# A change to a kernel

A Trainium2 kernel in raw Bass. Each change is traced through the code before it is run; then its result is given, and at the end why.

## The inputs

From the reference program:

~~~python
D_MODEL = 1024
BATCH = 1
SEQ = 256
DEPTH = 1
CTX_LEN = 256
GRID_W = 64
N_MIXERS = 2
EPS = 1e-6
N_MOD = 6
HG_EXPAND = 128
HG_HEADS = D_MODEL // HG_EXPAND
HG_DV = D_MODEL // HG_HEADS
HG_CHUNK = 64
N_HG_PROJ = 5
POOL_WINDOWS = (2, 4, 8, 16)
POOL_GROUPS = len(POOL_WINDOWS)
POOL_GDIM = D_MODEL // POOL_GROUPS
N_EXPERTS = 16
N_EXPERT_GROUPS = 4
EXPERTS_PER_GROUP = N_EXPERTS // N_EXPERT_GROUPS
TOP_K = 2
D_EXPERT = 256
DEPTH_2 = 4
CHUNK = 64
N_MIXERS_2 = 3
N_RET = (DEPTH_2 + 2) // 3
N_CONV = (DEPTH_2 + 1) // 3
N_SB = DEPTH_2 // 3
RET_HEADS = 4
RET_DK = D_MODEL // RET_HEADS
RET_DV = 2 * D_MODEL // RET_HEADS
ROPE_BASE = 10000.0
CONV_WIDTH = 31
SB_HEADS = 16
SB_DH = D_MODEL // SB_HEADS
SB_BLOCK = 128
D_FF = 4 * D_MODEL
_drawn_inputs = setup_inputs
def setup_inputs(seed=0):
    out = dict(first_inputs(seed))
    for name, value in second_inputs(seed + 1).items():
        if name != "x":
            out[name + "_2"] = value
    return out
def setup_inputs(seed=0):
    import zlib
    import numpy as np
    out = dict(_drawn_inputs(seed))
    spreads = {}
    factors = {'ctx': 3.501,
     'c_ctx': 4.236,
     'hg_lb_fwd': 2.786,
     'hg_lb_bwd': 2.729,
     'ret_q_norm_2': 3.88,
     'ret_k_norm_2': 3.925,
     'ret_gn_w_2': 4.004,
     'ret_gn_b_2': 7.964,
     'conv_pw1_b_2': 8.0,
     'conv_dw_b_2': 5.817,
     'conv_ln_w_2': 5.491,
     'conv_ln_b_2': 8.0,
     'conv_pw2_b_2': 7.091,
     'sb_q_norm_2': 8.0,
     'sb_k_norm_2': 26.847,
     'final_norm_2': 8.208}
    for name, (base, spread) in spreads.items():
        noise = np.random.default_rng([zlib.crc32(name.encode()), seed]).standard_normal(out[name].shape)
        drawn = base * np.exp(spread * noise) if base else spread * noise
        out[name] = __import__('jax').numpy.asarray(drawn.astype(out[name].dtype))
    for name, factor in factors.items():
        out[name] = (out[name] * factor).astype(out[name].dtype)
    return out
~~~

## The kernel

This version passes the check below. Parts that the changes do not touch are left out, as marked.

~~~python
from contextlib import ExitStack
import concourse.bass as bass
from concourse import mybir
F32 = mybir.dt.float32
F32R = mybir.dt.float32r
I32 = mybir.dt.int32
ALU = mybir.AluOpType
ACT = mybir.ActivationFunctionType
AX = mybir.AxisListType.X
MUL, ADD, SUB = ALU.mult, ALU.add, ALU.subtract
# ... lines 11 to 16 stand in the diff
C_END = 1792
C_RET, C_COS, C_SIN, C_SB, C_LT, C_MOE = 1792, 3328, 3584, 3840, 4224, 4240
C_ALL = 5016
# ... lines 20 to 42 left out
    def at(self, *event):
        return self.sem, self.table[event] if self.counted else 1
    def last(self):
        return self.sem, self.n
class Landed:
# ... lines 48 to 52 left out
    def all(self, n):
        return self.sem, 16 * n
class Banks:
# ... lines 56 to 58 left out
    def hold(self, pe, bank, *use):
        for name, value in self.freed.get(self.now.get(bank), ()):
            pe.wait_ge(self.signals[name].sem, value)
        self.now[bank] = use
        self.place[use] = bank
        return bank
# ... lines 65 to 68 left out
    def of(self, *use):
        return self.place.get(use, 0)
    def free(self, use, *signals):
        self.freed[use] = [(s.name, s.n) for s in signals]
RING, SIDE = (4, 5, 6, 7), (1, 2, 3)
# ... lines 74 to 153 left out
def build(nc, I, out, table):
    with ExitStack() as ctx:
        sem = lambda n: ctx.enter_context(nc.semaphore(n))
        sb = lambda n, s, d=F32: ctx.enter_context(nc.sbuf_tensor(n, s, d))
# ... lines 158 to 162 left out
        prj, trn, mm = signal("pe_project"), signal("pe_transpose"), signal("pe_product")
        whi_, ahi, aps, act = signal("act_weight_hi"), signal("act_hi"), signal("act_evacuate"), signal("act_other")
        wlv, vlo, vps, xr, vec = (signal("dve_weight_lo"), signal("dve_lo"), signal("dve_evacuate"),
# ... lines 166 to 171 left out
        xin, consts = (Landed(sem(n)) for n in ("x_landed", "consts_landed"))
# ... lines 173 to 177 left out
        banks = Banks(signals, table.setdefault("place", {}), table.setdefault("freed", {}))
        bank = [ctx.enter_context(nc.psum_tensor(f"bank{i}", [128, 512], F32)) for i in range(8)]
        X = [sb(f"X{i}", [128, D])[:, :] for i in range(2)]
# ... lines 181 to 185 left out
        CST = sb("CST", [128, C_END])
        PRM = sb("PRM", [128, 548])
        SM = sb("SM", [128, 256])
# ... lines 189 to 192 left out
        RWB = sb("RWB", [128, 144])
        ar = lambda o, n: ARENA[:, o:o + n]
        ident, ones = CST[:, C_ID:C_ID + 128], CST[:, C_ONE:C_ONE + 128]
        quads = CST[:, C_SEL:C_SEL + 32]
# ... lines 197 to 214 left out
        col, pt, at = {}, [], 0
# ... lines 216 to 226 left out
        HX, HC = [h[:, :, 0:256] for h in H16], [h[:, :, 256:512] for h in H16]
# ... lines 228 to 232 left out
        FT, FTC = eight(ar(2048, 2048)), eight(ar(4096, 2048))
# ... lines 234 to 236 left out
        MODT = SM[:, 80:144].rearrange("p (v t) -> p v t", t=16)
        slot = {0: 0, 1: 1, 3: 2, 4: 3}
        MRS = [G1B[:, 0:512], G2B[:, 512:1024]]
        MS = SM[:, 224:256]
        CSR = G2B[:, 0:256]
        sh1 = MODT[:, 0, :].rearrange("p (t v) -> p v t", v=2)
        sh2 = MODT[:, 2, :].rearrange("p (t v) -> p v t", v=2)[:, 0, :]
# ... lines 244 to 264 left out
        PG = [ar(4352 + 640 * i, 640) for i in range(2)]
        PT = [YH[:, 1024 + 256 * b:1280 + 256 * b] for b in range(4)] + [YL[:, 1024:1280]]
        PLACES = ((4,), (0, 1), (2, 3))
        FTB = ar(2048, 1024)
# ... lines 269 to 273 left out
        sg, sel, rk, wts = z(0, 32), z(32, 32), z(64, 32), z(96, 32)
        cc1, cc2 = z(128, 128), z(256, 128)
        gs, gr, gx, cnt, tot = z(384, 8), z(392, 8), z(400, 8), z(408, 8), z(424, 4)
# ... lines 277 to 283 stand in the diff
        def y_of(b, h):
            if h == 0:
                return YB0
# ... lines 287 to 289 left out
        HW = H16[0]
        HF = [HW[:, :, 0:256], HW[:, :, 256:512]]
# ... lines 292 to 296 left out
        RQK = [ar(2048 * s, 2048).rearrange("p (h m n) -> p h m n", h=4, m=2) for s in range(2)]
# ... lines 298 to 304 left out
        QG = [two(ar(11008, 512)), two(ar(13056, 512))]
# ... lines 306 to 339 left out
        INTO = {stage: HF if stage[0] == "ffn" else H8 for stage in CLOSE}
        gain_of = lambda stage, k: prm(GAIN[stage][0], GAIN[stage][1] + k)
        low_ready = lambda stage, q: (plo if q % 2 and stage not in CLOSE else vlo).at("n", stage, q)
        def load_rows(queue, k, landed):
            r, dst = 0, pt[k][0]
            for what, n in PARAMS[k]:
                ap = I[what]
                if what == "conv_dw_w_2":
                    src = ap.rearrange("o w (t p) -> (o w t) p", p=128)[124 * (k - 4):124 * (k - 3), :]
                    queue.dma_start(dst[r:r + n, :], src).then_inc(*landed())
                elif what in ("sb_q_norm_2", "sb_k_norm_2"):
                    queue.dma_start(dst[r:r + 1, 0:64], ap).then_inc(*landed())
                    queue.dma_start(dst[r:r + 1, 64:128], ap).then_inc(*landed())
                elif len(ap.shape) == 1:
                    queue.dma_start(dst[r:r + n, :], ap.rearrange("(t p) -> t p", p=128)).then_inc(*landed())
# ... lines 355 to 358 left out
        def sync_program(sp):
            state, moe = {}, base["moe"]
            def load(i):
                if i >= len(items):
                    return
                src, nk, nn = items[i]
# ... lines 365 to 367 left out
                if moe + 47 <= i < moe + 60 and i != moe + 49:
                    src = src(state["group"])
                if held[i] is not None:
                    sp.wait_ge(*wlow(held[i]))
                elif i < NR:
                    sp.wait_ge(*prj.at("mod_rows", MOD_FIRST[i // 2]))
# ... lines 374 to 382 left out
            def load_mod(n):
# ... lines 384 to 394 left out
                src = I["w_mod"][0][512 * half:512 * half + 512, 512 * c:512 * c + 512]
# ... lines 396 to 466 left out
        def tensor_program(pe):
            state = {"next": 0, "late": 0}
            def take():
                i = state["next"]
                state["next"] += 1
                nk = items[i][1]
                pe.wait_ge(*wlow(i))
                return i, [w[i % NS][:, :].rearrange("p (k n) -> p k n", k=nk) for w in (whi, wlo)]
# ... lines 475 to 478 left out
            def proj_b(use, acts=None, n=256, ready=None, group=RING, between=None):
                a = acts or H8
                bs = [banks.next(pe, group, "b", use, m) for m in range(n // 256)]
                i, w = take()
                if ready in CLOSE:
                    for q in range(4):
# ... lines 485 to 493 left out
                        pe.wait_ge(*vlo.at("n", ready, q))
                        for k in (2 * q, 2 * q + 1):
                            for m in range(2):
                                ps, c = bank[bs[0]][:, 256 * m:256 * m + 256], slice(128 * m, 128 * m + 128)
                                x = pe.matmul(ps, w[0][:, k, c], a[1][:, k, 0:n], start=False, stop=k == 7,
                                              skip_group_check=True)
# ... lines 500 to 514 left out
            def proj_w(use, ready=None):
                bs = [banks.next(pe, RING, "b", use, m) for m in range(2)]
                i, w = take()
                for k in range(8):
                    if ready is not None and k % 2 == 0:
                        if k == 2 and ready in CLOSE:
                            turned(ready, 1)
# ... lines 522 to 534 stand in the diff
            def proj_a(stage, acts, k0, begin, end):
                i, w = take()
                for h in range(2):
                    for m in range(2):
                        q = 2 * m + h
                        if begin:
                            banks.hold(pe, q, "acc", stage, q)
# ... lines 542 to 555 left out
            def columns(k, last=None):
                b = banks.next(pe, RING, "columns", k)
                for g in range(k, (last or k) + 1):
                    src, n, off = pt[g]
                    x = pe.transpose(bank[b][:, off - pt[k][2]:off - pt[k][2] + n], src[0:n, :], ident[0:n, 0:n])
                x.then_inc(*trn("columns", last or k))
            def rms_rows(stage):
                banks.hold(pe, 0, "rms", stage)
                pe.wait_ge(*vec.at("rstd", stage))
                for i in range(2):
                    x = pe.matmul(bank[0][:, 128 * i:128 * i + 128], ST[:, 8 + i:9 + i].to_broadcast([128, 128]), ident,
                                  start=True, stop=True)
                x.then_inc(*mm("rms", stage))
            def turned(stage, half):
                before = PREVIOUS[stage]
                for q in (2 * half, 2 * half + 1):
# ... lines 572 to 582 left out
                    x.then_inc(*trn("norm", stage, q))
            def norm(stage, xs, before=None, late=False, apart=()):
                for q in range(4):
                    if before is not None:
                        pe.wait_ge(*xr.at("x", before, q // 2))
                        pe.wait_ge(*xr.at("x", before, 2 + q // 2))
                    if q < len(apart):
                        b = banks.hold(pe, apart[q], "norm", stage, q)
                    else:
                        b = banks.next(pe, RING, "norm", stage, q)
                    for m in range(2):
                        for i in range(2):
                            k = 2 * q + m
                            x = pe.transpose(bank[b][:, 256 * m + 128 * i:256 * m + 128 * i + 128],
                                             xs[i][:, 128 * k:128 * k + 128], ident)
                    x.then_inc(*trn("norm", stage, q))
                if not late:
                    rms_rows(stage)
            def mod_rows(j):
                c = MOD_FIRST[j]
                b = banks.next(pe, SIDE, "mod_rows", c)
                if j == 0:
                    pe.wait_ge(*act.at("silu"))
                for k in range(8):
                    if k % 4 == 0:
                        pe.wait_ge(s_modf[2 * j + k // 4], 16)
                    w, t = MFIRST[2 * j + k // 4][:, 512 * (k % 4):512 * (k % 4) + 512], 32 * (k % 4)
                    x = pe.matmul(bank[b][t:t + 32, :], CSR[:, 32 * k:32 * k + 32], w, start=k < 4,
                                  stop=k >= 4)
                x.then_inc(*prj("mod_rows", c))
            def mod_cols(j):
                c = MOD_FIRST[j]
                b = banks.next(pe, SIDE, "mod_cols", c)
                pe.wait_ge(*act.at("mod_rows", c))
# ... lines 617 to 630 left out
            def warm(count):
                b = banks.next(pe, RING, "warm", count)
                pe.wait_ge(*vec.at("zeros"))
                for _ in range(count):
                    x = pe.matmul(bank[b][:, 0:256], HXX[:, 0:128], HXX[:, 0:256], start=True, stop=True)
                x.then_inc(*mm("warm", count))
                banks.free(("warm", count), mm)
            def unit_scores(u):
# ... lines 639 to 648 left out
                for h in range(2):
                    b = banks.hold(pe, 2 + h, "kdt", u, h)
                    for i in range(4):
                        src = (kd2[:, h, 0:128], kd2[:, h, 128:256], tmp[:, h, 256:384], tmp[:, h, 384:512])[i]
                        x = pe.transpose(bank[b][:, 128 * i:128 * i + 128], src, ident)
                    x.then_inc(*trn("kdt", u, h))
            def unit_state(u):
# ... lines 656 to 659 left out
                bs = [banks.hold(pe, 1 + h, "state", u, h) for h in range(2)]
# ... lines 661 to 713 left out
            def shifts():
                b = banks.next(pe, RING, "shifts")
                pe.wait_ge(*router.all(3))
                pe.wait_ge(*vps.at("mod_cols", 7))
                for k in range(8):
                    x = pe.matmul(bank[b][:, 0:16], sh2[:, k:k + 1].to_broadcast([128, 128]), rw[:, k, :], start=k == 0,
                                  stop=k == 7)
                x.then_inc(*mm("shifts"))
            def hgrn():
                warm(5)
                pe.wait_ge(*first.all(3))
                columns(0)
                warm(3)
                mod_rows(0)
# ... lines 728 to 742 stand in the diff
                    if j == 0:
                        pe.wait_ge(*cin.all(2))
                        norm("hg_c", XC, late=True, apart=SIDE)
                        rms_rows("hg_c")
                    if j == 1:
                        pe.wait_ge(*rows.all(17))
                        columns(2, 5)
                pe.wait_ge(*vlo.at("n", "hg_c", 3))
                for c in range(2):
                    for half in range(2):
# ... lines 753 to 762 left out
                        pe.wait_ge(*consts.all(1))
# ... lines 764 to 790 left out
                for j in range(4):
                    pe.wait_ge(*vlo.at("hg_y", j))
                    proj_a("hg", Y8, 2 * j, j == 0, j == 3)
                    if j == 0:
                        spread(2)
                        sums(3)
# ... lines 797 to 802 stand in the diff
                        bk = (0, 2)[c - 10]
                        if k == 0:
                            banks.hold(pe, bk, "mod_rows", c)
# ... lines 806 to 808 left out
                        x = pe.matmul(bank[bk][t:t + 32, :], cs[:, k, 0:1].to_broadcast([128, 32]), w, start=k < 4,
# ... lines 810 to 813 left out
                def mod_spread(c):
                    banks.hold(pe, 3, "mod_cols", c)
                    pe.wait_ge(*act.at("mod_rows", c))
                    rows = (G1B[:, 512:1024], G1B[:, 0:512])[c - 10]
                    pe.matmul(bank[3][:, :], quads[:, 0:1].to_broadcast([128, 128]), rows, start=True, stop=True).then_inc(
                        *trn("mod_cols", c))
                def gathered(b, piece, bk):
                    if b == 1:
                        pe.wait_ge(*vec.at("places", 1))
                    banks.hold(pe, bk, "gather", b, piece)
                    for k in range(4 * piece, 4 * piece + 4):
                        c = slice(128 * k, 128 * k + 128)
                        for i in range(2):
                            p = PG[i][:, 128 * b:128 * b + 128]
                            o = bank[bk][:, 128 * (k % 4):128 * (k % 4) + 128]
                            x = pe.matmul(o, X[i][:, c], p, start=i == 0, stop=i == 1)
                    x.then_inc(*mm("gather", b, piece))
                def places(r):
                    banks.hold(pe, 3, "places", r)
                    for b in PLACES[r]:
                        for i in range(2):
                            x = pe.transpose(bank[3][:, 256 * (b % 2) + 128 * i:256 * (b % 2) + 128 * i + 128],
                                             PL[i][:, 128 * b:128 * b + 128], ident)
# ... lines 837 to 845 left out
                def hidden(n, half):
# ... lines 847 to 849 left out
                    if n % 4 == 0:
                        pe.wait_ge(*vlo.at("h", b, half))
# ... lines 852 to 858 left out
                def turn(n):
                    bk = 1 if n < 19 else 6
# ... lines 861 to 865 left out
                def down(n):
                    b, j = divmod(n, 4)
                    pe.wait_ge(*vlo.at("moe_at", n))
# ... lines 869 to 883 left out
                def scatter(b, h):
# ... lines 885 to 888 left out
                    for part in range(2):
                        if part:
                            pe.wait_ge(*vlo.at("moe_y", b, h))
# ... lines 892 to 901 left out
                for q in range(4):
# ... lines 903 to 905 left out
                    for m in range(2):
                        for i in range(2):
                            k = 2 * q + m
                            x = pe.transpose(bank[b][:, 256 * m + 128 * i:256 * m + 128 * i + 128],
                                             X[i][:, 128 * k:128 * k + 128], ident)
                    x.then_inc(*trn("norm", "moe", q))
                    if q == 1:
                        mod_late(4)
                banks.hold(pe, 7, "router")
                pe.wait_ge(*vec.at("rws"))
# ... lines 916 to 929 stand in the diff
                g = [gr[:, 4 * i:4 * i + 4] for i in range(2)]
                pe.matmul(bank[3][:, 0:4], UT, g[0], start=True, stop=True)
                pe.matmul(bank[3][:, 4:8], ones, g[0], start=True, stop=False)
# ... lines 933 to 938 stand in the diff
                pe.wait_ge(*vec.at("chosen"))
                banks.hold(pe, 3, "weights")
                weights_of(0, 0).then_inc(*mm("weights"))
                for n in range(21):
                    b = n // 4
                    if n < 20:
# ... lines 945 to 965 left out
            def ffn(i):
                st = ("ffn", i)
                for j in range(17):
                    if j < 16:
                        proj_w((st, j), ready=st if j == 0 else None)
                    if j:
                        pe.wait_ge(*vlo.at(st, "y", j - 1))
                        proj_a(st, Y8, 2 * ((j - 1) % 4), j == 1, j == 16)
                        prj.also("y_free", st, j - 1)
            def ret(i):
# ... lines 976 to 996 left out
                for h in range(5):
# ... lines 998 to 1019 left out
                    if h:
                        pe.wait_ge(*vlo.at(st, h - 1, 0))
# ... lines 1022 to 1037 left out
            def conv():
# ... lines 1039 to 1044 left out
                bs = banks.next(pe, RING, "ln_sum")
# ... lines 1046 to 1180 left out
        def scalar_program(ac):
            state = {"next": 0}
            def split(i):
                if i >= len(items):
                    return
                ac.wait_ge(s_ld[place[i]], 16 * had[i])
                if i >= NS:
                    ac.wait_ge(*prj.at("item", i - NS))
                ac.copy(whi[i % NS][:, :], raw[place[i]][:, :]).then_inc(*whi_("w", i))
            def take(count=1):
                for _ in range(count):
                    state["next"] += 1
                    split(state["next"] + NS - 2)
# ... lines 1194 to 1200 left out
            def rstd(stage):
                ac.wait_ge(*vec.at("mean2", stage))
                ac.activation(ST[:, 12:14], ST[:, 10:12], ACT.Sqrt, bias=eps, scale=1.0 / D).then_inc(*act("rms", stage))
            def norm(stage, dst, shifted=False, late=False, ft=FT):
                if not late:
                    rstd(stage)
                for q in range(4):
                    ac.wait_ge(*(vec if shifted else vps).at("ft", stage, q))
                    ac.copy(dst[0][:, 2 * q:2 * q + 2, :], ft[:, 2 * q:2 * q + 2, :]).then_inc(*ahi("n", stage, q))
# ... lines 1210 to 1214 left out
            def seam(stage):
# ... lines 1216 to 1218 left out
                def high_part(q):
                    b = banks.of("norm", then, q)
                    ac.wait_ge(*trn.at("norm", then, q))
# ... lines 1222 to 1264 left out
            def hgrn():
# ... lines 1266 to 1275 left out
                def mod_out(j):
                    c = MOD_FIRST[j]
                    ac.wait_ge(*prj.at("mod_rows", c))
                    if j >= 2:
                        ac.wait_ge(*trn.at("mod_cols", MOD_FIRST[j - 2]))
                    b = banks.of("mod_rows", c)
                    ac.copy(MRS[j % 2], bank[b][:, :]).then_inc(*act("mod_rows", c))
                    banks.free(("mod_rows", c), act)
                def normed(q):
                    ac.wait_ge(*vec.at("ft", "hg_x", q))
                    ac.copy(HX[0][:, 2 * q:2 * q + 2, :], FT[:, 2 * q:2 * q + 2, :]).then_inc(*ahi("n", "hg_x", q))
                for d in range(2):
# ... lines 1288 to 1306 stand in the diff
                split(2)
                for j in range(4):
                    take()
                    if j == 0:
                        norm("hg_c", HC, shifted=True, late=True, ft=FTC)
# ... lines 1312 to 1315 left out
                for c in range(2):
# ... lines 1317 to 1319 left out
                    for m in (1, 3):
                        ac.copy(VT[:, m, 512 * c:512 * c + 512], bank[m][:, :]).then_inc(*aps("v", c, m))
# ... lines 1322 to 1341 left out
                def high(p):
                    s = slice(2 * p, 2 * p + 2)
                    ac.wait_ge(*vec.at("hg_y", p))
                    ac.copy(Y8[0][:, s, :], QO[:, s, :]).then_inc(*ahi("hg_y", p))
                for u in range(8):
                    ac.wait_ge(*trn.at("kdt", u, 0))
                    b = banks.of("kdt", u, 0)
                    ac.copy(KDT[:, 0, :, :], bank[b][:, :]).then_inc(*aps("kdt", u))
# ... lines 1350 to 1378 left out
            def moe():
                def mod_rows(c):
                    ac.wait_ge(*mm.at("mod_late", c, 1))
                    ac.copy((G1B[:, 512:1024], G1B[:, 0:512])[c - 10], bank[(0, 2)[c - 10]][:, :]).then_inc(
                        *act("mod_rows", c))
                    banks.free(("mod_rows", c), act)
                def modulated(b, piece):
                    bk = banks.of("gather", b, piece)
# ... lines 1387 to 1399 stand in the diff
                    ac.wait_ge(*prj.at("moe_y", b, h))
                    if b and h == 0:
                        ac.wait_ge(*mm.at("scatter", b - 1, 0))
                    if b == 4 and h:
                        ac.wait_ge(*mm.at("scatter", 0, 1))
                    ac.copy(y_of(b, h)[0], bank[4 + h][:, :]).then_inc(*ahi("moe_y", b, h))
# ... lines 1406 to 1409 left out
                def rows_out(q):
                    b = banks.of("norm", "moe", q)
                    ac.wait_ge(*trn.at("norm", "moe", q))
                    ac.copy(FT[:, 2 * q:2 * q + 2, :], bank[b][:, :]).then_inc(*aps("ft", "moe", q))
                    banks.free(("norm", "moe", q), aps)
                square(0)
                square(2)
                rows_out(0)
                rows_out(1)
# ... lines 1419 to 1432 stand in the diff
                    b = n // 4
                    if 0 < n < 20:
                        take()
                    if n:
                        bk = banks.of("moe_turn", n - 1)
# ... lines 1438 to 1440 left out
                        ac.copy(AT_[(n - 1) % 2][0], bank[bk][:, 0:256]).then_inc(*ahi("moe_at", n - 1))
# ... lines 1442 to 1450 left out
                    if n in (1, 4, 5):
                        r = (1, 4, 5).index(n)
                        ac.wait_ge(*trn.at("places", r))
                        for y in PLACES[r]:
                            ac.copy(PT[y], bank[3][:, 256 * (y % 2):256 * (y % 2) + 256]).then_inc(*aps("places", r))
# ... lines 1456 to 1473 left out
            def ffn(i):
                st = ("ffn", i)
                for j in range(17):
                    if j < 16:
# ... lines 1478 to 1481 left out
                        for m in range(2):
                            b = banks.of("b", (st, j), m)
                            ac.copy(TL[j % 2][:, m, :], bank[b][:, 256:512]).then_inc(*aps("low", st, j))
# ... lines 1485 to 1487 left out
                        ac.copy(yslot(j)[0], TU[j % 2]).then_inc(*ahi(st, "y", j))
# ... lines 1489 to 1693 left out
        def vector_program(ve):
            state = {"next": 0}
            def split(i):
                if i < len(items):
                    ve.wait_ge(*whi_.at("w", i))
                    ve.tensor_tensor(wlo[i % NS][:, :], raw[place[i]][:, :], f32(whi[i % NS][:, :]), SUB).then_inc(
                        *wlv("w", i))
            def take(count=1):
                for _ in range(count):
                    state["next"] += 1
                    split(state["next"] + NS - 2)
            def own(ins):
                ins.then_inc(*vec())
                ve.wait_ge(*vec.last())
# ... lines 1708 to 1713 left out
            def rstd(stage, before, at=0):
                ve.wait_ge(*act.at("x2", before, at + 3))
                p = ST[:, at:at + 4].rearrange("p (i h) -> p i h", h=2)
                ve.tensor_tensor(ST[:, 10:12], p[:, :, 0], p[:, :, 1], ADD).then_inc(*vec("mean2", stage))
                ve.wait_ge(*act.at("rms", stage))
                ve.reciprocal(ST[:, 8:10], ST[:, 12:14]).then_inc(*vec("rstd", stage))
                if stage == ("ret", 0):
                    ve.wait_ge(*vec.last())
                    ve.tensor_tensor(ST[:, 8:10], ST[:, 8:10], R1[:, 0:2], MUL).then_inc(*vec())
                    ve.tensor_tensor(ST[:, 12:14], ST[:, 12:14], R1[:, 2:4], MUL).then_inc(*vec("rstd", stage))
            def rows_of(stage):
                ve.wait_ge(*mm.at("rms", stage))
                ve.tensor_copy(RBC[:, :], bank[0][:, 0:256]).then_inc(*vps("rms", stage))
                banks.free(("rms", stage), vps)
                ve.wait_ge(*vps.last())
            def rms_rows(stage, before, at=0):
                rstd(stage, before, at)
                rows_of(stage)
            def norm(stage, scale, shift, dst, before, at=0, late=False):
                if not late:
                    rms_rows(stage, before, at)
                def low_part(q):
                    kk = slice(2 * q, 2 * q + 2)
                    ve.wait_ge(*ahi.at("n", stage, q))
                    ve.tensor_tensor(dst[1][:, kk, :], FT[:, kk, :], f32(dst[0][:, kk, :]), SUB).then_inc(
                        *vlo("n", stage, q))
                for q in range(4):
                    b = banks.of("norm", stage, q)
                    ve.wait_ge(*trn.at("norm", stage, q))
                    for m in range(2):
                        k = 2 * q + m
                        src, sc = bank[b][:, 256 * m:256 * m + 256], scale[:, k:k + 1]
                        if late:
                            x = ve.tensor_scalar(FT[:, k, :], src, sc, None, MUL)
                        else:
                            x = ve.scalar_tensor_tensor(FT[:, k, :], src, sc, RBC[:, :], MUL, MUL)
                        if m == 1 or shift is not None:
                            x.then_inc(*vps("ft", stage, q))
                    banks.free(("norm", stage, q), vps)
                    if shift is not None:
                        ve.wait_ge(*vps.last())
                        for m in range(2):
                            k = 2 * q + m
                            ve.tensor_scalar(FT[:, k, :], FT[:, k, :], shift[:, k:k + 1], None, ADD).then_inc(
                                *vec("ft", stage, q))
                    if q in (1, 3):
                        low_part(q - 1)
# ... lines 1761 to 1779 left out
            def seam(stage, factor=None):
                then = NEXT[stage]
                def low_part(q):
                    b, dst = banks.of("norm", then, q), INTO[then]
# ... lines 1784 to 1874 left out
            def unit_state(u):
                d = u % 2
                order = [0, 1, 2] if d == 0 else [3, 2, 1]
                bs = [banks.of("state", u, n) for n in range(3)]
# ... lines 1879 to 1881 left out
                for h in range(2):
                    ve.tensor_copy(SA[:, h, 0, :], bank[bs[h]][:, 0:128]).then_inc(*vec())
# ... lines 1884 to 1892 left out
            def hgrn():
# ... lines 1894 to 1912 left out
                def normalized(v):
                    stage, ft = (("hg_x", FT), ("hg_c", FTC))[v]
                    for q in range(4):
                        b = banks.of("norm", stage, q)
                        ve.wait_ge(*trn.at("norm", stage, q))
# ... lines 1918 to 1920 left out
                def modulated(v, q):
                    stage, ft = (("hg_x", FT), ("hg_c", FTC))[v]
                    ve.wait_ge(*vps.at("hat", stage, q))
                    for k in (2 * q, 2 * q + 1):
                        ve.tensor_scalar(ft[:, k, :], ft[:, k, :], MS[:, 8 * v + k:8 * v + k + 1], sh1[:, v, k:k + 1], MUL,
                                         ADD).then_inc(*vec("ft", stage, q))
                def low_part(v, q):
                    stage, ft, dst = (("hg_x", FT, HX), ("hg_c", FTC, HC))[v]
                    kk = slice(2 * q, 2 * q + 2)
                    ve.wait_ge(*ahi.at("n", stage, q))
                    ve.tensor_tensor(dst[1][:, kk, :], ft[:, kk, :], f32(dst[0][:, kk, :]), SUB).then_inc(
# ... lines 1932 to 1939 left out
                for d, name in enumerate(("hg_lb_fwd", "hg_lb_bwd")):
# ... lines 1941 to 1943 left out
                    ve.tensor_tensor(e0, a0, mx, SUB).then_inc(*vec())
                    ve.tensor_tensor(e1, a1, mx, SUB).then_inc(*vec("lb_max", d))
                    ve.wait_ge(*act.at("lb", d))
                    own(ve.tensor_tensor(mx, e0, e1, ADD))
# ... lines 1948 to 1970 stand in the diff
                normalized(1)
                for q in range(4):
                    modulated(1, q)
# ... lines 1974 to 1992 left out
                ve.wait_ge(*consts.all(1))
# ... lines 1994 to 2022 left out
                def scaled(p):
# ... lines 2024 to 2029 left out
                    ve.tensor_tensor(Y8[1][:, y, :], QO[:, y, :], f32(Y8[0][:, y, :]), SUB).then_inc(*vlo("hg_y", p))
# ... lines 2031 to 2068 left out
                add_gated("hg", G1B)
            def rank(dst, v, n, tie, c1, c2):
                g = v.shape[1]
# ... lines 2072 to 2082 stand in the diff
                    hh, hl = HT[b % 2]
                    ve.wait_ge(*ahi.at("h", b, piece))
                    ve.tensor_tensor(hl[:, 4 * piece:4 * piece + 4, :], FTB[:, o:o + 512].rearrange("p (k n) -> p k n", k=4),
                                     f32(hh[:, 4 * piece:4 * piece + 4, :]), SUB).then_inc(*vlo("h", b, piece))
                def outputs(b, h):
                    y = y_of(b, h)
                    ve.wait_ge(*ahi.at("moe_y", b, h))
                    ve.tensor_tensor(y[1], bank[4 + h][:, :], f32(y[0]), SUB).then_inc(*vlo("moe_y", b, h))
                    banks.free(("moe_y", b, h), vlo)
                def rows_out(q):
                    b = banks.of("norm", "moe", q)
                    ve.wait_ge(*trn.at("norm", "moe", q))
                    ve.tensor_copy(FT[:, 2 * q:2 * q + 2, :], two(bank[b][:, :])).then_inc(*vps("ft", "moe", q))
                    banks.free(("norm", "moe", q), vps)
# ... lines 2097 to 2103 stand in the diff
                    ve.scalar_tensor_tensor(sg[:, 16 * i:16 * i + 16], bank[7][:, 256 + 16 * i:272 + 16 * i],
                                            ST[:, 8 + i:9 + i], SHL, MUL, ADD).then_inc(*vec("logits"))
                banks.free(("router",), vec)
                ve.wait_ge(*router.all(4))
                halves = lambda ap: ap.rearrange("p (i e) -> p i e", i=2)
                quads = lambda ap: ap.rearrange("p (g e) -> p g e", e=4)
                c1, c2 = (t.rearrange("p (g i j) -> p g i j", g=8, i=4) for t in (cc1, cc2))
# ... lines 2111 to 2116 left out
                own(ve.tensor_reduce(gs, quads(sel), AX, ADD))
                rank(quads(gr), quads(gs), 4, LT, c1[:, 0:2], c2[:, 0:2])
                own(ve.tensor_scalar(gr, gr, 0.5, None, ALU.is_lt))
                vec.also("groups")
                own(ve.tensor_tensor(quads(rk), quads(rk), gr.rearrange("p (g e) -> p g e", e=1).to_broadcast([128, 8, 4]),
                                     MUL))
                own(ve.tensor_tensor(gx, gr, GROW, MUL))
                own(ve.tensor_reduce(base_, quads(gx), AX, ADD))
                own(ve.tensor_scalar(away, base_, -1.0, 384.0, MUL, ADD))
# ... lines 2126 to 2134 stand in the diff
                    ve.tensor_scalar(PG[i][:, 0:128], IOTA[:, 0:128], spot[:, i:i + 1], ST[:, 8 + i:9 + i], ALU.is_equal,
                                     MUL).then_inc(*vec("places", 0))
                own(ve.tensor_tensor(wts, rk, sg, MUL))
                own(ve.tensor_reduce(den, halves(wts), AX, ADD))
# ... lines 2139 to 2141 left out
                own(ve.tensor_reduce(quads(cwt), wts.rearrange("p (i g j) -> p i j g", i=2, g=4), AX, ADD))
                for i in range(2):
                    ve.tensor_scalar(PL[i], IOTA, spot[:, i:i + 1], None, ALU.is_equal).then_inc(*vec())
                own(ve.tensor_scalar(tot[0:1, :], bank[3][0:1, 8:12], 128.5, None, ALU.is_ge))
                own(ve.tensor_tensor(tot[0:1, :], tot[0:1, :], GROW[0:1, 0:4], MUL))
# ... lines 2147 to 2160 stand in the diff
                ve.wait_ge(*mm.at("weights"))
# ... lines 2162 to 2168 stand in the diff
                        mod_cols(n + 2)
                    if 0 < n < 20:
                        take()
                    if n:
                        bk = banks.of("moe_turn", n - 1)
                        ah, al = AT_[(n - 1) % 2]
                        ve.wait_ge(*ahi.at("moe_at", n - 1))
                        ve.tensor_tensor(al, bank[bk][:, 0:256].rearrange("p (k n) -> p k n", k=2), f32(ah), SUB).then_inc(
                            *vlo("moe_at", n - 1))
# ... lines 2178 to 2209 left out
                ve.wait_ge(*fgl.all(1))
# ... lines 2211 to 2215 left out
            def ffn(i):
                st = ("ffn", i)
                for j in range(16):
# ... lines 2219 to 2224 left out
                    ve.wait_ge(*aps.at("low", st, j))
# ... lines 2226 to 2232 left out
                    ve.tensor_tensor(yslot(j)[1], th, f32(yslot(j)[0]), SUB).then_inc(*vlo(st, "y", j))
# ... lines 2234 to 2242 left out
            def ret(i):
                st = ("ret", i)
                ve.wait_ge(*retc[i].all(1))
                def rotate(h8):
                    g, dst = QG[h8 % 2], RQK[h8 // 4][:, h8 % 4, :, :]
# ... lines 2248 to 2250 left out
                    ve.tensor_tensor(dst[:, 0, :], m1[:, 0, :], m2[:, 1, :], SUB).then_inc(*vec())
# ... lines 2252 to 2389 left out
            def stick():
# ... lines 2391 to 2446 left out
                def low(q):
                    b = banks.of("sb_y", q)
                    ve.wait_ge(*ahi.at("sb_y", q))
                    y = slice(2 * q, 2 * q + 2)
                    ve.tensor_tensor(Y8[1][:, y, :], two(bank[b][:, :]), f32(Y8[0][:, y, :]), SUB).then_inc(*vlo("sb_y", q))
                    banks.free(("sb_y", q), vlo)
# ... lines 2453 to 2496 left out
            ve.wait_ge(*finl.all(1))
            for i in range(2):
                ve.scalar_tensor_tensor(XN[i], X[i][:, :], ST[:, 8 + i:9 + i], FN, MUL, MUL).then_inc(*vec("final", i))
        def pool_program(po):
            def norm(stage, dst, ft=FT):
                for q in (1, 3):
                    kk = slice(2 * q, 2 * q + 2)
                    po.wait_ge(*ahi.at("n", stage, q))
                    po.tensor_tensor(dst[1][:, kk, :], ft[:, kk, :], f32(dst[0][:, kk, :]), SUB).then_inc(
                        *plo("n", stage, q))
# ... lines 2507 to 2521 left out
def constants():
# ... lines 2523 to 2542 left out
    f = np.float32(10000.0) ** (-np.arange(128, dtype=np.float32) / np.float32(128))
    ang = (np.arange(256, dtype=np.float32)[None, :] * f[:, None].astype(np.float32)).astype(np.float64)
    c[:, C_COS:C_COS + 256] = np.cos(ang)
    c[:, C_SIN:C_SIN + 256] = np.sin(ang)
    diag = np.where(p[None, :] < p[:, None], 0.0, NEG)
    c[:, C_SB:C_SB + 128] = diag
    c[:, C_SB + 256:C_SB + 384] = diag
# ... lines 2550 to 2556 stand in the diff
    import concourse.bacc as _bacc
    from concourse import mybir as _mybir
    from concourse.bass_utils import run_bass_kernel_spmd as _run
    table, arrays = {}, {}
    for _ in range(2):
# ... lines 2562 to 2571 left out
~~~

## The check

Each version is built for the chip and then run in the instruction-level simulator with its race detector on. The run must end, and the outputs must be finite and agree with the reference within bounds. A version can fail by a data race, a semaphore race, a deadlock, NaN or inf, wrong values, a read of memory that it has not written, or a refusal by the build. The simulator fills memory that was never written with NaN and refuses most reads of bytes that still belong to an earlier tile. The race detector takes semaphore waits and drains, with what follows from them, as order. Queue order serves between TensorE's matmuls and transposes, except in the row-tile case below; on another engine it does not order a compute instruction's write after an earlier compute instruction's read, whatever the distance. It also counts as data races, when nothing orders them, two engines on one PSUM bank and 32-partition quadrant, reads included; two matmuls from different row tiles of one tiling mode into one bank and quadrant; and two Pool instructions in which different Q7 cores both read or both write the same 16 partitions, the cores being counted from each operand's start partition. A wait on an engine's compute instruction covers its earlier compute instructions. Most reads of SBUF or PSUM bytes last written under another tensor's name are refused, padding included.

## Change 1, to the kernel above

~~~diff
--- before.py
+++ after.py
@@ -11,6 +11,7 @@
 D = 1024
 EPS = 1e-6
 NEG = -1e30
+LEAST = 1.1754944e-38
 NR, NS = 3, 4
 C_ID, C_SEL, C_BLK, C_ONE, C_MF, C_MB, C_RF, C_RB = 0, 128, 256, 384, 512, 640, 768, 1280
 C_FIRST = 160
@@ -277,7 +278,7 @@
         den, rank_, over, spot, base_, away = (z(432 + 2 * k, 2) for k in range(6))
         CW, cwt = SM[:, 18:38], SM[:, 38:46]
         rw = RW.rearrange("p (k e) -> p k e", k=8)
-        LGT = ar(9600, 256)[0:16, :]
+        LGT = ar(9600, 256)
         AG = [ar(9472 + 512 * i, 256) for i in range(2)]
         AU = [ar(9472 + 512 * i + 256, 256) for i in range(2)]
         AT_ = [[t[:, 256 * i:256 * i + 256].rearrange("p (k n) -> p k n", k=2) for t in (YH, YL)] for i in range(2)]
@@ -522,13 +523,12 @@
                         pe.wait_ge(*low_ready(ready, k // 2))
                     for m in range(2):
                         c = slice(128 * m, 128 * m + 128)
-                        if k:
-                            pe.matmul(bank[bs[m]][:, 0:256], w[1][:, k, c], HW[:, k, 0:256], start=False, stop=False,
-                                      skip_group_check=True)
-                        x = pe.matmul(bank[bs[m]][:, :], w[0][:, k, c], HW[:, k, :], start=k == 0, stop=k == 7,
-                                      skip_group_check=True)
-                        if not k:
-                            pe.matmul(bank[bs[m]][:, 0:256], w[1][:, k, c], HW[:, k, 0:256], start=False, stop=False,
+                        pe.matmul(bank[bs[m]][:, :], w[0][:, k, c], HW[:, k, :], start=k == 0, stop=False,
+                                  skip_group_check=True)
+                for m in range(2):
+                    for k in range(8):
+                        c = slice(128 * m, 128 * m + 128)
+                        x = pe.matmul(bank[bs[m]][:, 0:256], w[1][:, k, c], HW[:, k, 0:256], start=False, stop=k == 7,
                                       skip_group_check=True)
                 x.then_inc(*prj("item", i))
                 prj.also("b", use)
@@ -728,15 +728,14 @@
                 pe.wait_ge(*early.all(6))
                 columns(1)
                 mod_rows(1)
+                pe.wait_ge(*xin.all(2))
+                norm("hg_x", X, late=True)
+                rms_rows("hg_x")
                 mod_cols(0)
                 mod_cols(1)
-                pe.wait_ge(*xin.all(2))
-                norm("hg_x", X, late=True)
                 mod_rows(2)
-                rms_rows("hg_x")
+                mod_rows(3)
                 mod_cols(2)
-                warm(4)
-                mod_rows(3)
                 mod_cols(3)
                 for j in range(4):
                     proj_b(("q", j), H16, 256, "hg_x" if j == 0 else None)
@@ -797,6 +796,12 @@
                     if j == 1:
                         spread(3)
             def moe():
+                def fill(at, count):
+                    banks.hold(pe, 5, "fill", at)
+                    for _ in range(count):
+                        x = pe.matmul(bank[5][:, 0:128], ident, ident, start=True, stop=True)
+                    x.then_inc(*mm("fill", at))
+                    banks.free(("fill", at), mm)
                 def mod_late(count):
                     for n in range(state["late"], state["late"] + count):
                         c, k = 10 + n // 8, n % 8
@@ -916,14 +921,17 @@
                 for k in range(8):
                     if k % 2 == 0:
                         pe.wait_ge(*(aps if k < 4 else vps).at("ft", "moe", k // 2))
-                    x = pe.matmul(bank[7][0:16, 0:256], rw[:, k, :], FT[:, k, :], start=k == 0, stop=k == 7)
+                    t = 32 * (k % 4)
+                    x = pe.matmul(bank[7][t:t + 32, 0:256], RWB[:, 16 * k:16 * k + 32], FT[:, k, :], start=k < 4, stop=k >= 4)
                 x.then_inc(*mm("router"))
                 mod_late(4)
                 pe.wait_ge(*aps.at("logits"))
                 for i in range(2):
-                    x = pe.transpose(bank[7][:, 256 + 16 * i:272 + 16 * i], LGT[:, 128 * i:128 * i + 128], ident[0:16, 0:16])
+                    x = pe.matmul(bank[7][:, 256 + 16 * i:272 + 16 * i], LGT[:, 128 * i:128 * i + 128], quads[:, 0:16],
+                                  start=True, stop=True)
                 x.then_inc(*trn("logits"))
                 mod_late(8)
+                fill(0, 14)
                 banks.hold(pe, 3, "counts")
                 pe.wait_ge(*router.all(4))
                 pe.wait_ge(*vec.at("groups"))
@@ -933,6 +941,7 @@
                 pe.matmul(bank[3][:, 4:8], UT, g[1], start=False, stop=True)
                 pe.matmul(bank[3][:, 8:12], ones, g[0], start=True, stop=False)
                 pe.matmul(bank[3][:, 8:12], ones, g[1], start=False, stop=True).then_inc(*mm("counts"))
+                fill(1, 9)
                 pe.wait_ge(*vec.at("places", 0))
                 gathered(0, 0, 4)
                 gathered(0, 1, 5)
@@ -1288,19 +1297,19 @@
                     ac.wait_ge(*vec.at("lb_max", d))
                     ac.activation(SM[:, 58:74], SM[:, 58:74], ACT.Exp).then_inc(*act("lb", d))
                 mod_out(0)
-                mod_out(1)
                 ac.wait_ge(*mm.at("warm", 3))
                 ac.wait_ge(*xin.all(2))
                 sum_squares(X, "hg_x")
                 rstd("hg_x")
-                mod_out(2)
+                mod_out(1)
                 normed(0)
                 normed(1)
+                mod_out(2)
+                split(0)
+                split(1)
                 mod_out(3)
-                split(0)
                 normed(2)
                 normed(3)
-                split(1)
                 ac.wait_ge(*cin.all(2))
                 sum_squares(XC, "hg_c", 4)
                 rstd("hg_c")
@@ -1387,13 +1396,16 @@
                     ac.wait_ge(*mm.at("gather", b, piece))
                     if b:
                         ac.wait_ge(*vlo.at("h", b - 1, piece))
-                    for k in range(4 * piece, 4 * piece + 4):
+                    for k in range(4 * piece, 4 * piece + (4 if b else 2)):
                         o = 128 * (k % 4)
                         ac.activation(FTB[:, 128 * k:128 * k + 128], bank[bk][:, o:o + 128], ACT.Identity,
                                       scale=MS[:, 16 + k:17 + k], bias=sh2[:, k:k + 1]).then_inc(*act("ftb", b, piece))
-                    banks.free(("gather", b, piece), act)
+                    if b:
+                        banks.free(("gather", b, piece), act)
                 def high(b, piece):
-                    ac.wait_ge(*(vec if b == 0 and piece else act).at("ftb", b, piece))
+                    ac.wait_ge(*act.at("ftb", b, piece))
+                    if b == 0:
+                        ac.wait_ge(*vec.at("ftb", 0, piece))
                     o = 512 * piece
                     ac.copy(HT[b % 2][0][:, 4 * piece:4 * piece + 4, :], FTB[:, o:o + 512]).then_inc(*ahi("h", b, piece))
                 def outputs(b, h):
@@ -1419,14 +1431,14 @@
                 square(1)
                 square(3)
                 rstd("moe")
-                take()
                 ac.wait_ge(*mm.at("router"))
-                ac.copy(LGT, bank[7][0:16, 0:256]).then_inc(*aps("logits"))
+                ac.copy(LGT, bank[7][:, 0:256]).then_inc(*aps("logits"))
                 ac.wait_ge(*vec.at("logits"))
                 ac.activation(sg, sg, ACT.Sigmoid).then_inc(*aps("router"))
-                take()
+                take(2)
                 modulated(0, 0)
                 high(0, 0)
+                modulated(0, 1)
                 high(0, 1)
                 mod_rows(10)
                 for n in range(21):
@@ -1948,23 +1960,23 @@
                     own(ve.reciprocal(mx, mx))
                     own(ve.tensor_tensor(LB[:, 8 * d:8 * d + 8], e0, mx, MUL))
                     own(ve.tensor_tensor(LB1[:, 8 * d:8 * d + 8], e1, mx, MUL))
+                rstd("hg_x", "hg_x")
+                rows_of("hg_x")
                 mod_cols(0)
                 mod_cols(2)
                 scales_of(0)
-                rstd("hg_x", "hg_x")
-                rows_of("hg_x")
                 normalized(0)
                 modulated(0, 0)
                 modulated(0, 1)
+                split(0)
                 low_part(0, 0)
+                split(1)
                 mod_cols(1)
                 mod_cols(3)
                 scales_of(1)
                 modulated(0, 2)
                 modulated(0, 3)
-                split(0)
                 low_part(0, 2)
-                split(1)
                 rstd("hg_c", "hg_c", 4)
                 split(2)
                 rows_of("hg_c")
@@ -2072,11 +2084,9 @@
                 vi = v.rearrange("p g (i j) -> p g i j", j=1).to_broadcast([128, g, n, n])
                 vj = v.rearrange("p g (i j) -> p g i j", i=1).to_broadcast([128, g, n, n])
                 tt = tie.rearrange("p (g i j) -> p g i j", g=1, i=n).to_broadcast([128, g, n, n])
-                own(ve.tensor_tensor(c1, vj, vi, ALU.is_gt))
-                own(ve.tensor_tensor(c2, vj, vi, ALU.is_equal))
-                own(ve.tensor_tensor(c2, c2, tt, MUL))
-                own(ve.tensor_tensor(c1, c1, c2, ADD))
-                own(ve.tensor_reduce(dst, c1, AX, ADD))
+                own(ve.tensor_tensor(c1, vj, vi, SUB))
+                own(ve.tensor_tensor(c2, c1, tt, ALU.is_gt))
+                own(ve.tensor_reduce(dst, c2, AX, ADD))
             def moe():
                 def low(b, piece):
                     o = 512 * piece
@@ -2097,7 +2107,6 @@
                 rows_out(2)
                 rows_out(3)
                 rstd("moe", "hg")
-                take()
                 ve.wait_ge(*vec.last())
                 ve.wait_ge(*trn.at("logits"))
                 for i in range(2):
@@ -2126,9 +2135,8 @@
                 ve.wait_ge(*mm.at("counts"))
                 own(ve.tensor_tensor(cnt, bank[3][:, 0:8], gr, MUL))
                 own(ve.tensor_reduce(rank_, quads(cnt), AX, ADD))
-                own(ve.tensor_scalar(over, rank_, 127.5, None, ALU.is_ge))
-                own(ve.tensor_tensor(spot, rank_, base_, ADD))
-                own(ve.tensor_tensor(over, over, away, MUL))
+                ve.tensor_tensor(spot, rank_, base_, ADD).then_inc(*vec())
+                own(ve.scalar_tensor_tensor(over, rank_, 127.5, away, ALU.is_ge, MUL))
                 own(ve.tensor_tensor(spot, spot, over, ADD))
                 ve.wait_ge(*mm.at("mod_late", 10, 0))
                 for i in range(2):
@@ -2147,14 +2155,14 @@
                 own(ve.tensor_reduce(den[0:1, 0:1], tot[0:1, :], AX, ADD))
                 ve.tensor_scalar(GI[0:1, 0:1], den[0:1, 0:1], 1.0 / 128, None, MUL).then_inc(*vec("chosen"))
                 banks.free(("counts",), vec)
-                low(0, 0)
-                ve.wait_ge(*mm.at("gather", 0, 1))
-                for k in range(4, 8):
-                    o = 128 * (k % 4)
-                    ve.tensor_scalar(FTB[:, 128 * k:128 * k + 128], bank[5][:, o:o + 128], MS[:, 16 + k:17 + k],
-                                     sh2[:, k:k + 1], MUL, ADD).then_inc(*vec("ftb", 0, 1))
-                banks.free(("gather", 0, 1), vec)
-                low(0, 1)
+                for piece in range(2):
+                    ve.wait_ge(*mm.at("gather", 0, piece))
+                    for k in (4 * piece + 2, 4 * piece + 3):
+                        o = 128 * (k % 4)
+                        ve.tensor_scalar(FTB[:, 128 * k:128 * k + 128], bank[4 + piece][:, o:o + 128], MS[:, 16 + k:17 + k],
+                                         sh2[:, k:k + 1], MUL, ADD).then_inc(*vec("ftb", 0, piece))
+                    low(0, piece)
+                    banks.free(("gather", 0, piece), vlo)
                 for i in range(2):
                     ve.tensor_scalar(PG[i][:, 128:640], IOTA[:, 128:640], spot[:, i:i + 1], ST[:, 8 + i:9 + i],
                                      ALU.is_equal, MUL).then_inc(*vec("places", 1))
@@ -2162,7 +2170,7 @@
                 ve.tensor_copy(CW[:, 0:4], bank[3][:, 0:4]).then_inc(*vps("weights"))
                 banks.free(("weights",), vps)
                 ve.wait_ge(*vps.last())
-                take()
+                take(2)
                 for n in range(21):
                     b = n // 4
                     if n in (8, 9):
@@ -2550,7 +2558,7 @@
     c[:, C_MOE:C_MOE + 640] = np.arange(640)[None, :]
     c[:, C_MOE + 640:C_MOE + 768] = p[:, None] < p[None, :]
     c[:, C_MOE + 768:C_MOE + 776] = 128.0 * (np.arange(8)[None, :] % 4)
-    c[:, C_LT:C_LT + 16] = (np.arange(4)[None, :] < np.arange(4)[:, None]).reshape(-1)
+    c[:, C_LT:C_LT + 16] = np.where(np.arange(4)[None, :] < np.arange(4)[:, None], -LEAST, 0.0).reshape(-1)
     return c
 def kernel(**inputs):
     import numpy as _np
~~~

### Trace

1. The hunks in order.
 - `LEAST` is a new Python constant.
 - `LGT` grows from 16 to 128 partitions of ARENA 9600..9855.
 - `proj_w`: all high-weight matmuls first, then the low-weight ones, in `bank[bs[m]]`.
 - PE `hgrn`: `norm("hg_x")` and `rms_rows` move up, `warm(4)` goes, `mod_rows(3)` precedes `mod_cols(2)`.
 - PE `moe`: new `fill` in bank 5.
 - Router: eight matmuls into four 32-partition strips of bank 7, then a `quads` matmul replaces the transpose; two fills.
 - ACT `hgrn`: `mod_out` and `split` reordered.
 - ACT `modulated`/`high`: block 0 does two of four k per piece, with a second wait.
 - ACT and DVE: `take` calls regrouped as `take(2)`.
 - DVE `hgrn`: `rstd`, `rows_of` and `split` reordered.
 - DVE `rank`: five operations become three.
 - DVE `over`/`spot`: one fused operation.
 - DVE block 0: k = 2,3 from bank 4 and k = 6,7 from bank 5.
 - Constants: `C_LT` holds -LEAST or 0.

2. `proj_w`. Is every bit set before a low product adds? For k = 0 the high product has `start=True` over all 512 columns of `bank[bs[m]]`, and k = 1..7 add. The low products then run `start=False` on columns 0:256, whose bits are set. The last is m = 1, k = 7, and `x.then_inc(*prj("item", i))` hangs on it. PSUM writes land in issue order by the Trainium skill's page "PSUM — Partial Sum Buffer". The sum contains the same terms. Closed.

3. Router. k = 0..3 start at t = 0, 32, 64, 96; k = 4..7 add to the same strips. By that page a `first_mm` clears one bank on the written quadrants, so four starts do not disturb each other. The stationary slice at k = 7 is `RWB[:, 112:144]`, the whole width of the 144-column tensor. Who writes columns 128:144 and whether `rw` is a view of RWB stands in left-out lines. Their products land in strip rows 16..31, and `quads[:, 0:16]` is used as a strip selector, so they should be weighted zero. `quads` is a view of CST columns 128:160, within `C_FIRST = 160`. ACT's copy waits `mm.at("router")`, PE waits `aps.at("logits")` before writing columns 256:288. Closed as far as printed.

4. `rank`. Is the tie kept? The difference is vj - vi, tested greater than -2^-126 for j < i and greater than 0 otherwise. Equal values give 0 > -2^-126, true only for j < i, as before. A sigmoid-scale negative difference is far below -2^-126. `own` orders c1, c2 and dst. For `over`, (rank_ >= 127.5) * away equals the old pair; `spot` increments `vec` and the next `own` waits `vec.last()`, covering both. Closed.

5. `fill`. `banks.hold(pe, 5, "fill", at)` waits for bank 5's former user. `banks.free(("fill", at), mm)` uses the same key, so `gathered(0, 1, 5)` waits for fill 1. Only PE touches bank 5 there, with `ident` finite and landed. Events ("fill", 0) and ("fill", 1) are distinct. Closed.

6. `hgrn` order. Can it stall? PE `rms_rows("hg_x")` waits DVE `rstd`, which waits ACT's sums, which follow `mod_out(0)` and `warm` 3. `mod_out(1)` needs PE's earlier `mod_rows(1)`. SIDE banks run rows0→1, rows1→2, cols0→3, cols1→1, rows2→2, rows3→3, cols2→1, cols3→2, each freed by ACT or DVE steps reachable by then. No cycle shows. ACT's `split(0)` and `split(1)` now precede `mod_out(3)`'s wait on `mod_rows`; whether `whi` shares bytes with `MFIRST[6:8]` stands in left-out lines, so nothing rests on it.

7. `take(2)`. ACT splits two items before block 0, DVE after `weights`. ACT's split needs a landed load and a finished old item, none of which needs the delayed DVE splits as printed. PE's gathers do not take an item. No cycle seen.

8. Block 0, piece 0. ACT runs `modulated(0, 0)`:
 - `ac.wait_ge(*mm.at("gather", b, piece))`; b = 0 skips the `vlo` wait.
 - k = 0, 1: reads `bank[4][:, 0:128]` and `[:, 128:256]`, all 128 partitions, incrementing `act("ftb", 0, 0)`.
 DVE runs its loop with piece = 0:
 - `ve.wait_ge(*mm.at("gather", 0, piece))`.
 - k = 2, 3: reads `bank[4 + piece][:, o:o + 128]` with o = 256, 384, that is bank 4, all 128 partitions, incrementing `vec("ftb", 0, 0)`.
 Both engines wait for one event, the PE gather into bank 4.

9. Is one reader ordered after the other? ACT first: `high(0, 0)` has the new `vec.at("ftb", 0, piece)` wait, but it comes after ACT's two PSUM reads. DVE: `low(0, 0)` waits `ahi.at("h", 0, 0)`, after DVE's reads. Before its reads DVE passes `own(...)` on `vec` and the "chosen" step, none waiting on `act("ftb", ...)`. ACT's earlier waits are `vec.at("logits")` and the splits, all long before DVE's reads. Neither order follows.

10. Does column disjointness help? The same PSUM page says two engines on one bank and quadrant collide even at disjoint columns, reads against reads included, and the check counts it. The columns 0:256 and 256:512 lie in one 2 KiB bank and all four quadrants are shared. The old code gave ACT bank 4 and DVE bank 5, and this block removes that division.

11. Piece 1 repeats it: ACT `modulated(0, 1)` follows `high(0, 0)`; DVE's piece 1 follows `low(0, 0)`. After `ahi("h", 0, 0)` both go to bank 5, ACT on columns 0:256, DVE on 256:512, again with only the gather wait. The `banks.free(..., vlo)` orders only the next PE writer, after both readers.

12. Weighing. The arithmetic, the fills and the router strips close as far as printed. The reads of banks 4 and 5 by ACT and DVE are unordered on every schedule, with fully printed code on both sides. The forecast is a PSUM bank conflict, met first in block 0 of the experts, reported as a data race.

Verdict before the run: it fails with a data race (chance of passing: 5 in 100).

### Result

The version failed with a data race.

~~~text
PsumBankConflict: PSUM bank conflict (core 0): DVE READ(bank4) and the earlier Activation READ(bank4) both use PSUM bank 4, partitions 0-31, and nothing orders them: the earlier instruction is Activation instruction #217 and engine DVE is only synchronized with Activation instructions through #213.
Prior Instruction I-12718 : ACT Activation out=[dt.float32@ARENA_set+2176:[[14848, 128], [1, 128]]] in=[dt.float32@bank4_set+128:[[512, 128], [1, 128]], dt.float32@SM_set+114:[[256, 128], [2, 1]], dt.float32@SM_set+241:[[256, 128], [1, 1]], 0] func=ActivationFunctionType.Identity  update:S[act_other]++1
Current Instruction I-15776 : DVE TensorScalarPtr wait:S[pe_product]>=46 out=[dt.float32@ARENA_set+2304:[[14848, 128], [1, 128]]] in=[dt.float32@bank4_set+256:[[512, 128], [1, 128]], dt.float32@SM_set+242:[[256, 128], [1, 1]], dt.float32@SM_set+116:[[256, 128], [2, 1]]] op0=AluOpType.mult reverse0=False op1=AluOpType.add reverse1=False apply_transpose=False is_tensor_scalar_addr=False is_scalar_tensor_tensor=False is_tensor_tensor_scan=False negate_second_output=False  update:S[dve_other]++1
~~~

## Why change 1 failed

Another version passed the same check. Against the failing version:

~~~diff
--- before.py
+++ after.py
@@ -833,6 +833,15 @@
                             o = bank[bk][:, 128 * (k % 4):128 * (k % 4) + 128]
                             x = pe.matmul(o, X[i][:, c], p, start=i == 0, stop=i == 1)
                     x.then_inc(*mm("gather", b, piece))
+                def first_gathered(piece):
+                    for e in range(2):
+                        b = banks.hold(pe, ((4, 5), (7, 1))[piece][e], "gather", 0, piece, e)
+                        for m in range(2):
+                            k = 4 * piece + 2 * e + m
+                            for i in range(2):
+                                x = pe.matmul(bank[b][:, 128 * m:128 * m + 128], X[i][:, 128 * k:128 * k + 128],
+                                              PG[i][:, 0:128], start=i == 0, stop=i == 1)
+                        x.then_inc(*mm("gather", 0, piece, e))
                 def places(r):
                     banks.hold(pe, 3, "places", r)
                     for b in PLACES[r]:
@@ -943,8 +952,8 @@
                 pe.matmul(bank[3][:, 8:12], ones, g[1], start=False, stop=True).then_inc(*mm("counts"))
                 fill(1, 9)
                 pe.wait_ge(*vec.at("places", 0))
-                gathered(0, 0, 4)
-                gathered(0, 1, 5)
+                first_gathered(0)
+                first_gathered(1)
                 pe.wait_ge(*vec.at("chosen"))
                 banks.hold(pe, 3, "weights")
                 weights_of(0, 0).then_inc(*mm("weights"))
@@ -1392,16 +1401,17 @@
                         *act("mod_rows", c))
                     banks.free(("mod_rows", c), act)
                 def modulated(b, piece):
-                    bk = banks.of("gather", b, piece)
-                    ac.wait_ge(*mm.at("gather", b, piece))
+                    bk = banks.of("gather", b, piece) if b else banks.of("gather", 0, piece, 0)
                     if b:
+                        ac.wait_ge(*mm.at("gather", b, piece))
                         ac.wait_ge(*vlo.at("h", b - 1, piece))
+                    else:
+                        ac.wait_ge(*mm.at("gather", 0, piece, 0))
                     for k in range(4 * piece, 4 * piece + (4 if b else 2)):
                         o = 128 * (k % 4)
                         ac.activation(FTB[:, 128 * k:128 * k + 128], bank[bk][:, o:o + 128], ACT.Identity,
                                       scale=MS[:, 16 + k:17 + k], bias=sh2[:, k:k + 1]).then_inc(*act("ftb", b, piece))
-                    if b:
-                        banks.free(("gather", b, piece), act)
+                    banks.free(("gather", b, piece) if b else ("gather", 0, piece, 0), act)
                 def high(b, piece):
                     ac.wait_ge(*act.at("ftb", b, piece))
                     if b == 0:
@@ -2156,13 +2166,13 @@
                 ve.tensor_scalar(GI[0:1, 0:1], den[0:1, 0:1], 1.0 / 128, None, MUL).then_inc(*vec("chosen"))
                 banks.free(("counts",), vec)
                 for piece in range(2):
-                    ve.wait_ge(*mm.at("gather", 0, piece))
+                    ve.wait_ge(*mm.at("gather", 0, piece, 1))
                     for k in (4 * piece + 2, 4 * piece + 3):
-                        o = 128 * (k % 4)
-                        ve.tensor_scalar(FTB[:, 128 * k:128 * k + 128], bank[4 + piece][:, o:o + 128], MS[:, 16 + k:17 + k],
+                        src = bank[(5, 1)[piece]][:, 128 * (k % 2):128 * (k % 2) + 128]
+                        ve.tensor_scalar(FTB[:, 128 * k:128 * k + 128], src, MS[:, 16 + k:17 + k],
                                          sh2[:, k:k + 1], MUL, ADD).then_inc(*vec("ftb", 0, piece))
+                    banks.free(("gather", 0, piece, 1), vec)
                     low(0, piece)
-                    banks.free(("gather", 0, piece), vlo)
                 for i in range(2):
                     ve.tensor_scalar(PG[i][:, 128:640], IOTA[:, 128:640], spot[:, i:i + 1], ST[:, 8 + i:9 + i],
                                      ALU.is_equal, MUL).then_inc(*vec("places", 1))
~~~

Change 1 splits the first block's modulation by column inside one PSUM bank. ACT's loop `range(4 * piece, 4 * piece + (4 if b else 2))` reads `bank[bk]` columns 0:256, bank 4 for piece 0. DVE's new loop reads `bank[4 + piece][:, o:o + 128]` at o = 256 and 384, the same bank. Both wait only for `mm.at("gather", 0, piece)`; the cross-waits in `high` and `low` come after the reads.

The message fits: DVE waits on `S[pe_product]>=46` and reads `bank4_set+256`; the earlier Activation read is `bank4_set+128`, k = 1. DVE is ordered only through Activation #213, that read is #217. The columns are disjoint, but the skill's PSUM page and the check count two engines on one bank and quadrant, reads included.

In the kernel before, ACT read all of piece 0 from bank 4 and DVE all of piece 1 from bank 5.

The repair gives each engine its own bank: `first_gathered` writes banks 4 and 5 for piece 0, 7 and 1 for piece 1. ACT reads 4 and 7, DVE `bank[(5, 1)[piece]]`. This cures the fault.

A chip could give a wrong result if the reads overlap in time: the same page measured ScalarE-read against VectorE-read raising `PSUM_COLLISION` with wrong data. This kernel was not run on a chip.

The trace in hindsight. The forecast was right. Steps 8 to 10 decided it: the two engines, bank 4, the single gather wait, and the rule that disjoint columns do not help. The message confirms each.

Step 7 holds: ACT's `take(2)` stands before block 0, and DVE's stands after `weights`, behind its `low` calls for block 0. Step 3 is false where it calls `RWB[:, 112:144]` the whole width of the 144-column tensor: the slice is its last 32 columns. The conclusion of that step does not rest on it.

Step 11's second conflict, bank 5 in piece 1, was not reached by the run; the passing version removes it too, with banks 7 and 1.

Steps 3 and 6 left RWB's columns 128:144 and the `MFIRST` sharing to unprinted lines. The repair changes neither, and it passed the check.

To carry over. When a change divides one PSUM tile's columns between ScalarE and VectorE, check that each engine reads its own bank or that a wait orders the two reads; a shared wait on the producing matmul does not order them.
